# A change to a kernel

A Trainium2 kernel in raw Bass. Each change is traced through the code before it is run; then its result is given, and at the end why.

## The inputs

From the reference program:

~~~python
D_MODEL = 1024
BATCH = 1
SEQ = 256
DEPTH = 1
N_MIXERS = 4
NORM_EPS = 1e-6
NEG_INF = -1e30
F32 = jnp.float32
MOBA_HEADS = 16
MOBA_HEAD_DIM = D_MODEL // MOBA_HEADS
MOBA_BLOCK = 256
MOBA_TOPK = 3
MOBA_Q_CHUNK = 16
RWKV_HEAD_DIM = 64
RWKV_HEADS = D_MODEL // RWKV_HEAD_DIM
RWKV_DECAY_LORA = 64
RWKV_AAA_LORA = 64
RWKV_GATE_LORA = 160
RWKV_GN_EPS = 64e-5
RWKV_N_MIX = 6
SSD_D_INNER = 2 * D_MODEL
SSD_HEAD_DIM = 64
SSD_HEADS = SSD_D_INNER // SSD_HEAD_DIM
SSD_GROUPS = 4
SSD_STATE = 128
SSD_CONV = 4
SSD_CHUNK = 128
SSD_CONV_DIM = SSD_D_INNER + 2 * SSD_GROUPS * SSD_STATE
SSD_IN_DIM = SSD_D_INNER + SSD_CONV_DIM + SSD_HEADS
SSD_NORM_EPS = 1e-5
CONF_KERNEL = 31
CONF_LN_EPS = 1e-5
D_FF = 2816
FFN_CONV = 3
HEAD_DIM = 64
N_SB_HEADS = 8
N_FOX_HEADS = 8
SB_WIDTH = N_SB_HEADS * HEAD_DIM
FOX_WIDTH = N_FOX_HEADS * HEAD_DIM
MIX_WIDTH = SB_WIDTH + FOX_WIDTH
IN_WIDTH = 3 * SB_WIDTH + 3 * FOX_WIDTH + N_FOX_HEADS
BLOCK_Q = 128
N_MOD = 9
EPS = 1e-6
def setup_inputs(seed=0):
    out = dict(first_inputs(seed))
    for name, value in second_inputs(seed + 1).items():
        if name != "x":
            out[name + "_2"] = value
    return out
def setup_inputs(seed=0):
    import zlib
    import numpy as np
    out = dict(_drawn_inputs(seed))
    spreads = {}
    factors = {'norm_mix': 6.647,
     'norm_ffn': 3.605,
     'ffn_conv_b': 6.878,
     'b_mod_2': 3.667,
     'g_ffn1_2': 6.365,
     'g_mix_2': 4.587,
     'g_q_2': 8.0,
     'g_k_2': 8.0,
     'g_ffn2_2': 7.975}
    for name, (base, spread) in spreads.items():
        noise = np.random.default_rng([zlib.crc32(name.encode()), seed]).standard_normal(out[name].shape)
        drawn = base * np.exp(spread * noise) if base else spread * noise
        out[name] = jnp.asarray(drawn.astype(out[name].dtype))
    for name, factor in factors.items():
        out[name] = (out[name] * factor).astype(out[name].dtype)
    return out
~~~

## The kernel

This version passes the check below. Parts that the changes do not touch are left out, as marked.

~~~python
from contextlib import ExitStack
import numpy as np
import concourse.bass as bass
from concourse import mybir
ALU = mybir.AluOpType
ACT = mybir.ActivationFunctionType
F32 = mybir.dt.float32
F32R = mybir.dt.float32r
BF16 = mybir.dt.bfloat16
AX_X = mybir.AxisListType.X
P = 128
S = 256
D = 1024
KD = D // P
FF = 2816
KF = FF // P
C = 256
KS = 8
SA = S + 2
EPS = 1e-6
NEG = -1e30
NCOL = P + 4 * 44 + 8 + 1
VEC = ("norm_mix", "norm_ffn", "norm_final", "g_ffn1_2", "g_mix_2", "g_ffn2_2", "b_mod_2")
VC = {name: 8 * i for i, name in enumerate(VEC)}
LAST_AGE = 5
LAG = 1
RAW = 3
SPL = 3
MR = 3
NMU = 72
PAD_H = 168
RAW_GROUPS = {"up2": 4, "qkv3": 3, "up4": 4}
RAW_OF = {"up2": 0, "qkv3": 1, "up4": 2}
LATE_OF = {"up1": 0, "up2": 1, "qkv3": 2, "up4": 3}
S_BANKS = (4, 5, 1, 3)
HALVES = ("qkv1", "o1", "qkv3", "o3")
NORM_BANK, T_BANK, O_BANK = 4, 6, 7
NORM_OF = {"qkv1": 0, "up1": 1, "up2": 2, "qkv3": 3, "up4": 4}
FFN_OF = {"up1": 0, "down1": 0, "up2": 1, "down2": 1, "up4": 2, "down4": 2}
NEXT_NORM = {"o1": "up1", "down1": "up2", "down2": "qkv3", "o3": "up4"}
def slab_table(a):
    def slabs_of(tag, w, k_tiles, cols, width=C):
        found = []
        for c0 in cols:
            for k0 in range(0, k_tiles, KS):
                nk = min(KS, k_tiles - k0)
                src = w[k0 * P:(k0 + nk) * P, c0:c0 + width].rearrange("(k p) c -> p k c", p=P)
                found.append((tag, c0, k0, nk, k0 + nk == k_tiles, width, src))
        return found
    def pairs(tags, ws, k_tiles, cols):
        return [s for c0 in cols for tag, w in zip(tags, ws) for s in slabs_of(tag, w, k_tiles, [c0])]
    def o_slabs(w):
        cut = []
        for lo_k, hi_k in ((0, 6), (6, 8)):
            for c0 in (0, C):
                src = w[lo_k * P:hi_k * P, c0:c0 + C].rearrange("(k p) c -> p k c", p=P)
                cut.append(("o", c0, lo_k, hi_k - lo_k, hi_k == KD, C, src))
        return cut + slabs_of("o", w, KD, range(0, D, C))[2:]
    up, down, w_in = a["ffn_w_up"][0], a["ffn_w_down"][0], a["w_in_2"][0]
    allc = range(0, D, C)
    phases = [
        ("qkv1", slabs_of("qkv", a["moba_w_qkv"][0], KD, [c + h for c in range(0, D, C) for h in (0, D, 2 * D)])),
        ("o1", o_slabs(a["moba_w_o"][0])),
        ("up1", pairs(("cg", "cu"), (up[:, 0:FF], up[:, FF:2 * FF]), KD, range(0, FF, C))),
        ("down1", slabs_of("down", down, KF, allc)),
        ("up2", pairs(("g", "u"), (a["w1_gate_2"][0], a["w1_up_2"][0]), KD, range(0, FF, C))),
        ("down2", slabs_of("down", a["w1_down_2"][0], KF, allc)),
        ("qkv3", slabs_of("f", w_in, KD, [2976], 104)
         + slabs_of("qkv", w_in, KD, [0, 512, 1024, 1536, 2048, 2560, 256, 768, 1280, 1792, 2304, 2816])),
        ("o3", o_slabs(a["w_o_2"][0])),
        ("up4", pairs(("g", "u"), (a["w2_gate_2"][0], a["w2_up_2"][0]), KD, range(0, FF, C))),
        ("down4", slabs_of("down", a["w2_down_2"][0], KF, allc)),
    ]
    return [(ph,) + s for ph, ss in phases for s in ss]
MOD_STEPS = {
# ... lines 76 to 79 left out
def qkv_base(ph, c0):
    return c0 // P if ph == "qkv1" else QKV3_TILE[c0 // 512 * 512] + (c0 % 512) // P
class Steps:
    def __init__(self):
        self.list, self.place, self.count = [], {}, {}
    def put(self, kind, *key):
        n = self.count.get(kind, 0) + 1
        self.count[kind] = n
        self.place[(kind,) + key] = n
        self.list.append((kind,) + key)
    def nth(self, kind, *key):
        return self.place[(kind,) + key]
class Plan:
    def __init__(self, slabs):
        self.slabs = slabs
        self.st = st = Steps()
        self.chunk_done = {}
        self.groups = []
        self.heads = []
        self.group_of = {}
        self.first_of = {}
        self.w_of = {}
        self.unnormed = set()
        self.lay()
    def lay(self):
        slabs, st = self.slabs, self.st
        todo, offered, rounded = [], {}, []
        def offer(i, k_end=None):
            if i >= len(slabs):
                return
            nk = slabs[i][4]
            for k in range(offered.get(i, 0), nk if k_end is None else min(nk, k_end), 2):
                todo.append((i, k // 2, k + 2 >= nk))
                offered[i] = k + 2
        def lower():
            i, q, final = rounded.pop(0)
            st.put("lo", i, q)
            if final:
                st.put("load", i + RAW)
        def fill(n=1, force=False):
            for _ in range(min(n, len(todo) - (0 if force else LAG))):
                i, q, final = todo.pop(0)
                st.put("hi", i, q)
                rounded.append((i, q, final))
                if len(rounded) > 1:
                    lower()
        def fill_through(i):
            while todo and todo[0][0] <= i:
                fill(1, force=True)
            while rounded and rounded[0][0] <= i:
                lower()
        offer(0)
        for n in range(KD):
            st.put("ain", "qkv1", n)
            if n % 2:
                fill(1, force=True)
                lower()
                st.put("sq", "qkv1", n // 2)
# ... lines 138 to 145 left out
        def mod_step():
            u = mod["u"]
            c, kt = divmod(u, 8)
            if u >= NMU:
                return
            mod["u"] = u + 1
            st.put("mod", u)
            if kt == 7:
                st.put("modout", c)
        def pend():
# ... lines 156 to 187 left out
        def enter():
            n = len(self.heads)
            self.heads += [waiting.pop(0), waiting.pop(0)]
            flight.append([n, 0])
            advance(n, 0)
        def attend():
            for pair in flight:
                pair[1] += 1
            if flight and flight[0][1] == LAST_AGE:
                advance(*flight.pop(0))
            old = list(flight)
            if waiting and (not flight or flight[-1][1] > 1):
                enter()
            for pair in old:
                advance(*pair)
# ... lines 203 to 206 left out
        def evict(g):
            ph, tag, c0 = self.groups[g]
            if tag == "qkv":
                st.put("evict", g, 0)
                base = qkv_base(ph, c0)
                if ph == "qkv3" and (4 <= base < 8 or 12 <= base < 16):
                    pending.append(("qkn", ph, base))
                if base >= 16:
# ... lines 215 to 249 left out
        for i, (ph, tag, c0, k0, nk, last, width, _) in enumerate(slabs):
# ... lines 251 to 268 left out
            fill_through(i)
            for kt in range(nk):
                kg = k0 + kt
                while tag == "o" and kg not in o_ready:
                    if not flight and not waiting:
                        pend()
                    attend()
                if deferred and kt == 2:
                    st.put("norm", norm)
                    if norm == "up2":
                        scaling.extend(range(KD))
                    evict(deferred.pop())
                    if ph in RAW_GROUPS:
                        ready.extend(range(KD))
                st.put("mm", i, kt)
                if ready and not deferred and (kt % 2 == 0 or ph == "qkv3") and (i > self.first_of[ph] + 1 or kt > 3):
                    n = ready.pop(0)
                    st.put("latey", ph, n)
                    if n:
                        st.put("latelo", ph, n - 1)
                    if n == KD - 1:
                        st.put("latelo", ph, n)
                if scaling and kt % 4 == 3 and i > 56:
                    st.put("xscale", scaling.pop(0))
                if kt % 2 == 1:
                    done += 1
                    self.chunk_done[i, kt // 2] = done
                    offer(i + SPL, kt + 1)
                    if i > 0:
                        fill(1)
                    attend()
                if kt == 3:
                    pend()
                if i == 2 and kt == 6:
                    st.put("ccol")
                if kt == 3:
                    for _ in range(MOD_STEPS[ph](i)):
                        mod_step()
            offer(i + SPL)
            if last:
                assert g == len(self.groups)
                self.groups.append((ph, tag, c0))
                group += 1
                if first and tag not in ("o", "down", "cg"):
                    deferred.append(g)
                else:
# ... lines 315 to 326 left out
    def __init__(self, eng):
        self.eng, self.seen = eng, {}
    def wait_ge(self, sem, value):
        if value > 0 and self.seen.get(sem.name, 0) < value:
            self.eng.wait_ge(sem, value)
            self.seen[sem.name] = value
def build_program(nc, a, out):
    with ExitStack() as ctx:
        def sb(name, shape, dt=F32):
            return ctx.enter_context(nc.sbuf_tensor(name, shape, dt))
        def sem(name):
            return ctx.enter_context(nc.semaphore(name))
        banks = [ctx.enter_context(nc.psum_tensor(f"bank{i}", [P, 512], F32)) for i in range(8)]
# ... lines 340 to 342 left out
        XT = sb("XT", [P, KD, S])
        sb("pad_a", [P, 48])
        A = sb("A", [P, KD, 2, S], F32R)
        Ahi, Alo = A[:, :, 0, :], A[:, :, 1, :]
        with ExitStack() as scope:
            ca = scope.enter_context(nc.sbuf_tensor("ca", [P, 4, S], F32))
            hb = scope.enter_context(nc.sbuf_tensor("hb", [P, 2, S], F32))
            B = scope.enter_context(nc.sbuf_tensor("B", [P, KD, 2, SA], F32R))
        Bhi, Blo = B[:, :, 0, :], B[:, :, 1, :]
        QKV = sb("QKV", [P, 24, S])
# ... lines 353 to 357 left out
        tmp = sb("tmp", [P, 4, S])
        identf = sb("identf", [P, P])
        meanf = sb("meanf", [P, P])
        blk = sb("blk", [P, P])
        upn = sb("upn", [P, P])
# ... lines 363 to 383 left out
        with ExitStack() as scope:
            Hhi = scope.enter_context(nc.sbuf_tensor("Hhi", [P, KF, S], F32R))
            Hlo = scope.enter_context(nc.sbuf_tensor("Hlo", [P, KF, S], F32R))
# ... lines 387 to 389 left out
        FA = sb("FA", [P, 4, S], F32R)
        FB = sb("FB", [P, 4, S], F32R)
# ... lines 392 to 404 left out
        s_evicted = sem("s_evicted")
# ... lines 406 to 408 left out
        s_sq, s_acc, s_sums, s_ln, s_root = sem("s_sq"), sem("s_acc"), sem("s_sums"), sem("s_ln"), sem("s_root")
# ... lines 410 to 435 left out
        nth_evicted = {g: k + 1 for k, g in enumerate(g for g in range(len(groups)) if g not in by_silu)}
        res_g = {g: k + 1 for k, g in enumerate(g for g, x in enumerate(groups) if x[1] in ("o", "down"))}
        last_slab = {g: i for i, g in plan.group_of.items()}
        qkv_group = {(ph, qkv_base(ph, c0) + j): g for g, (ph, tag, c0) in enumerate(groups) if tag == "qkv" for j in range(2)}
        NORMS = ("qkv1", "up1", "up2", "qkv3", "up4")
        SHIFTED = {"up2": 1, "qkv3": 2, "up4": 3}
        ROOT_OF = {"qkv1": 1, "up1": 2, "up2": 3, "qkv3": 5, "up4": 6}
        SHIFT_OF = {"up2": (0, 1, "g_ffn1_2"), "qkv3": (3, 4, "g_mix_2"), "up4": (6, 7, "g_ffn2_2")}
        GATE_OF = {"down2": (2, 0.5), "o3": (5, 1.0), "down4": (8, 0.5)}
        HCOL_OF = {"down2": 1, "o3": 2, "down4": 3}
        def halved(g):
            return groups[g][0] in HALVES and g not in unnormed
        def at(g, i, c0=0, c1=S):
            if halved(g):
                return banks[2 * (g % 2)][:, i * S + c0:i * S + c1]
            return banks[2 * (g % 2) + i][:, c0:c1]
        def head_bank(n):
            return banks[S_BANKS[n % 4]]
        def chunk_of_group(g):
            i = last_slab[g]
            return plan.chunk_done[i, slabs[i][4] // 2 - 1]
        def res_group(ph, n):
            return next(g for g, x in enumerate(groups) if x[0] == ph and x[1] in ("o", "down") and x[2] // P in (n, n - 1))
        def emptied(need, g):
            if g in by_silu:
                need.wait_ge(s_silu, 2 * silu_g[g])
            elif g >= 0:
                need.wait_ge(s_evicted, nth_evicted[g])
        BEFORE = {"up1": "o1", "up2": "down1", "qkv3": "down2", "up4": "o3"}
        def heads_tiles(n):
            kind, ph, h = heads[n]
            return h // 2, 64 * (h % 2)
# ... lines 468 to 471 left out
            def load(i):
                if i >= len(slabs):
                    return
                nk, width, src = slabs[i][4], slabs[i][6], slabs[i][7]
                if i >= RAW:
                    q = (slabs[i - RAW][4] + 1) // 2 - 1
                    need.wait_ge(s_wlo, nth("lo", i - RAW, q))
                sp.dma_start(raw[:, i % RAW, 0:nk, 0:width], src).then_inc(s_raw[i % RAW], 16)
            def mod_load(u):
                if u >= NMU:
                    return
                need.wait_ge(s_msum, u - MR + 1)
                sp.dma_start(mring[:, u % MR, :], a["w_mod"][:, u, :]).then_inc(s_mring[u % MR], 16)
            def store(n):
                g = res_group("down4", n)
                if n % 2 == 0:
                    need.wait_ge(s_xeven, res_g[g])
                else:
                    emptied(need, g)
                sp.dma_start(out[:, n, :], XT[:, n, :]).then_inc(s_out[n // 2], 16)
# ... lines 492 to 509 left out
        def _(pool):
            need = Once(pool)
            made = [0]
            def put(t, value):
                need.wait_ge(s_const, made[0])
                pool.memset(t, value).then_inc(s_const, 1)
                made[0] += 1
            def keep(t, pattern, op, fill, mult):
                need.wait_ge(s_const, made[0])
                pool.affine_select(out=t, in_=t, compare_op=op, fill=fill, base=0, pattern=pattern,
                                   channel_multiplier=mult).then_inc(s_const, 1)
                made[0] += 1
            put(identf[:, :], 0.0)
            keep(identf[:, :], [[-1, P]], ALU.not_equal, 1.0, 1)
            put(meanf[:, :], 1.0 / D)
            put(identb[:, :], 0.0)
            keep(identb[:, :], [[-1, P]], ALU.not_equal, 1.0, 1)
# ... lines 527 to 536 left out
            def spread_f():
                last = plan.first_of["qkv3"] - 1
                pool.wait_ge(s_chunk, plan.chunk_done[last, slabs[last][4] // 2 - 1])
                pool.memset(FA[:, :, :].bitcast(F32), 1.0).then_inc(s_fset, 1)
                pool.memset(FB[:, :, :].bitcast(F32), 1.0).then_inc(s_fset, 1)
                pool.wait_ge(s_fset, 2)
                pool.wait_ge(s_fsplit, 2)
                for h in range(8):
                    i, r0 = h // 2, 64 * (h % 2)
                    for q in range(2):
                        pool.dma_start(FA[r0 + q:r0 + q + 1, i, :], fr[96 + h:97 + h, q, :]).then_inc(s_fmove, 16)
                        pool.dma_start(FB[r0 + 2 + q:r0 + 3 + q, i, :], fr[96 + h:97 + h, 2 + q, :]).then_inc(s_fmove, 16)
# ... lines 549 to 553 left out
        def _(act):
# ... lines 555 to 557 left out
            def exp_ln():
                if table[0] != "exp_ln":
                    act.add_instruction(mybir.InstLoadActFuncSet(
                        name=nc.get_next_instruction_name(), engine=mybir.EngineType.Activation, act_func_set_id=6))
                    table[0] = "exp_ln"
            def silu():
                if table[0] != "silu":
                    act.add_instruction(mybir.InstLoadActFuncSet(
                        name=nc.get_next_instruction_name(), engine=mybir.EngineType.Activation, act_func_set_id=18))
                    table[0] = "silu"
# ... lines 568 to 571 left out
            def weights(i, q):
                width, k0, k1 = slabs[i][6], 2 * q, 2 * q + 2
                if i == 0:
                    need.wait_ge(s_first[q], 16)
                else:
                    need.wait_ge(s_raw[i % RAW], 16 * (i // RAW + (i % RAW > 0)))
                need.wait_ge(s_chunk, plan.chunk_done.get((i - SPL, q), 0))
                act.activation(whi[:, i % SPL, k0:k1, 0:width], raw[:, i % RAW, k0:k1, 0:width], ACT.Copy).then_inc(s_whi, 1)
            def x_here(ph, n):
                if ph == "qkv1":
                    need.wait_ge(s_x[n // 2], 16)
                    return
                g = res_group(BEFORE[ph], n)
                if n % 2 == 0:
                    need.wait_ge(s_xeven, res_g[g])
                else:
                    emptied(need, g)
            def a_in(ph, n):
                x_here(ph, n)
                if ph == "qkv1":
                    need.wait_ge(s_vec, 16)
                    g = vec[:, VC["norm_mix"] + n:VC["norm_mix"] + n + 1]
                else:
                    need.wait_ge(s_gcol, SHIFTED[ph])
                    g = gcol[:, n:n + 1]
                o = Bhi if ph in RAW_OF else Ahi
                act.activation(o[:, n, 0:S], XT[:, n, :], ACT.Copy, scale=g).then_inc(s_ahi, 1)
# ... lines 599 to 621 left out
            def norm_columns():
                need.wait_ge(s_fcol0, 1)
                need.wait_ge(s_eps, 2)
                exp_ln()
                act.activation(fcol[:, :], fcol[:, :], ACT.Ln, bias=epsc[:, 0:1]).then_inc(s_fcol0, 1)
                need.wait_ge(s_fcol0, 2)
                act.activation(fcol[:, :], fcol[:, :], ACT.Exp, scale=0.5).then_inc(s_fcol, 1)
            def root(o, src, e):
                need.wait_ge(s_root, ln[0])
                act.activation(lnb[:, :], src, ACT.Ln, bias=epsc[:, e:e + 1]).then_inc(s_ln, 1)
                ln[0] += 1
                need.wait_ge(s_ln, ln[0])
                act.activation(o, lnb[:, :], ACT.Exp, scale=-0.5).then_inc(s_root, 1)
            def norm(ph):
                b = banks[NORM_BANK]
                exp_ln()
                need.wait_ge(s_eps, 2)
                need.wait_ge(s_sums, NORMS.index(ph) + 1)
                if ph == "up2":
                    root(Rr[:, 0, :], b[:, S:2 * S], 1)
                    root(Rr[:, 1, :], b[:, 0:S], 0)
                else:
                    root(Rr[:, 0, :], b[:, 0:S], 0)
                if ph in ("up1", "up2", "up4"):
                    silu()
            def late_hi(ph, n):
                need.wait_ge(s_latey, 8 * LATE_OF[ph] + n + 1)
                if ph == "up1":
                    act.activation(Ahi[:, n, :], yb[:, n % 4, :], ACT.Copy).then_inc(s_ahi, 1)
                else:
                    sh = 8 * SHIFT_OF[ph][0] + n
                    act.activation(Ahi[:, n, :], yb[:, n % 4, :], ACT.Identity, bias=modT[:, sh:sh + 1]).then_inc(s_nhi, 1)
            def shift_hi(ph):
                need.wait_ge(s_shcopy, SHIFTED[ph])
                act.activation(Bhi[:, :, S:SA], shb[:, :, :], ACT.Copy).then_inc(s_shhi, 1)
            def condition():
                need.wait_ge(s_cond, 16)
                silu()
                act.activation(cact[:, :], cact[:, :], ACT.Silu).then_inc(s_cact, 1)
            def evict(g, part):
# ... lines 662 to 675 left out
                elif tag == "qkv":
                    base = qkv_base(ph, c0)
                    if ph == "qkv3" and (4 <= base < 8 or 12 <= base < 16):
                        emptied(need, g)
                        if nth("qkn", base) > 1:
# ... lines 681 to 712 left out
            def hidden_hi(g):
                ph, tag, c0 = groups[g]
                n = 2 * (c0 // C)
                need.wait_ge(s_h0, pair_g[g])
                act.activation(Hhi[:, n, :], hb[:, 0, :], ACT.Copy).then_inc(s_hhi, 1)
                if tag == "cu":
                    need.wait_ge(s_h1, pair_g[g])
                else:
                    emptied(need, g)
                act.activation(Hhi[:, n + 1, :], hb[:, 1, :], ACT.Copy).then_inc(s_hhi, 1)
            def first_passes(n):
                first_pass(n)
                first_pass(n + 1)
# ... lines 726 to 749 left out
            def turned(n):
                i = n % 4
                need.wait_ge(s_tpe, t_use["turn", n] + 1)
                if n >= 4:
                    need.wait_ge(s_val, n // 2 - 1)
                act.activation(W8[:, 2 * i + 1, :], banks[T_BANK][:, 0:3 * P], ACT.Copy).then_inc(s_w, 1)
            def later(n):
                i = n % 4
                exp_ln()
                need.wait_ge(s_lsum, stick[n])
                act.activation(W8[:, 2 * i + 1, :], W8[:, 2 * i, :], ACT.Exp).then_inc(s_w, 1)
            def values(n):
                f = heads[n][2] // 2
                need.wait_ge(s_val, n // 2 + 1)
                act.activation(Ohi[:, f, :], banks[O_BANK][:, 0:S], ACT.Copy).then_inc(s_ohi, 1)
            def v_turned(ph, tile):
                need.wait_ge(s_tpe, t_use["vturn", ph, tile] + 1)
                c = (tile - 16) * P
                src = banks[T_BANK][:, 0:2 * S].rearrange("p (a c) -> p a c", a=2)
                act.activation(Vn[:, :, c:c + S], src, ACT.Copy).then_inc(s_vn, 1)
            def qk_norm(base):
                k = nth("qkn", base)
                lb = tmp[:, 2:4, :].rearrange("p a b -> p (a b)")
                exp_ln()
                need.wait_ge(s_eps, 1)
                need.wait_ge(s_tpe, t_use["qkn", base] + 1)
                need.wait_ge(s_qkn, k - 1)
                act.activation(lb, banks[T_BANK][:, :], ACT.Ln, bias=epsc[:, 0:1], scale=1.0 / 64).then_inc(s_qln, 1)
                need.wait_ge(s_qln, k)
                act.activation(lb, lb, ACT.Exp, scale=-0.5).then_inc(s_qr, 1)
# ... lines 780 to 786 left out
        def _(dve):
# ... lines 788 to 791 left out
            def weights(i, q):
                width, k0, k1 = slabs[i][6], 2 * q, 2 * q + 2
                hi, lo = whi[:, i % SPL, k0:k1, 0:width], wlo[:, i % SPL, k0:k1, 0:width]
                need.wait_ge(s_whi, nth("hi", i, q))
                dve.tensor_tensor(lo, raw[:, i % RAW, k0:k1, 0:width], hi.bitcast(F32), ALU.subtract).then_inc(s_wlo, 1)
            def a_in(ph, n):
                g = vec[:, VC["norm_mix"] + n:VC["norm_mix"] + n + 1] if ph == "qkv1" else gcol[:, n:n + 1]
                need.wait_ge(s_ahi, 8 * NORM_OF[ph] + n + 1)
                hi, lo = (Bhi, Blo) if ph in RAW_OF else (Ahi, Alo)
                dve.scalar_tensor_tensor(out=lo[:, n, 0:S], in0=XT[:, n, :], scalar=g, in1=hi[:, n, 0:S].bitcast(F32),
                                         op0=ALU.mult, op1=ALU.subtract).then_inc(s_alo, 1)
            def norm_columns():
                f0 = VC["norm_final"]
                need.wait_ge(s_vec, 16)
                dve.tensor_tensor(fcol[:, :], vec[:, f0:f0 + 8], vec[:, f0:f0 + 8], ALU.mult).then_inc(s_fcol0, 1)
            def add_squares(ph, q):
                if q == 0 or (ph == "up1" and q == 3):
                    return
                for j in range(2 if ph == "up2" else 1):
                    need.wait_ge(s_sq, sq_index[ph, q, j])
                    need.wait_ge(s_acc, acc_index[ph, q, j] - 1)
                    dve.tensor_tensor(acc[:, j, :, :], acc[:, j, :, :], sq[:, :, :], ALU.add).then_inc(s_acc, 1)
            def have_r(ph):
                need.wait_ge(s_root, ROOT_OF[ph])
# ... lines 816 to 831 left out
            def late_lo(ph, n):
                y, hi, lo = yb[:, n % 4, :], Ahi[:, n, :].bitcast(F32), Alo[:, n, :]
                if ph == "up1":
                    need.wait_ge(s_ahi, 8 + n + 1)
                    dve.tensor_tensor(lo, y, hi, ALU.subtract).then_inc(s_alo, 1)
                else:
                    sh = 8 * SHIFT_OF[ph][0] + n
                    need.wait_ge(s_nhi, 8 * RAW_OF[ph] + n + 1)
                    dve.scalar_tensor_tensor(out=lo, in0=y, scalar=modT[:, sh:sh + 1], in1=hi,
                                             op0=ALU.add, op1=ALU.subtract).then_inc(s_nlo, 1)
# ... lines 842 to 858 left out
            def gates(ph):
                cs, scl = GATE_OF[ph]
                need.wait_ge(s_mod, cs + 1)
                dve.tensor_scalar(hcol[:, :], modT[:, 8 * cs:8 * cs + 8], 1.0, scl, ALU.add, ALU.mult).then_inc(s_hcol, 1)
            def first_columns():
                scale_q()
                norm_columns()
            def scale_q():
                need.wait_ge(s_rest, 16)
                dve.tensor_scalar(gqk[:, 0:4], gqk[:, 0:4], 0.125, None, ALU.mult).then_inc(s_gq, 1)
            def mod_dot(u):
                w = mring[:, u % MR, :]
                need.wait_ge(s_mring[u % MR], 16 * (u // MR + 1))
                need.wait_ge(s_cact, 1)
                dve.scalar_tensor_tensor(out=w, in0=w, scalar=1.0, in1=cact[:, :], op0=ALU.mult, op1=ALU.mult,
                                         accum_out=msum[:, u:u + 1]).then_inc(s_msum, 1)
            def mod_out(c):
                bm = VC["b_mod_2"] + 8 * c
                need.wait_ge(s_msum, 8 * c + 8)
                dve.tensor_tensor(modT[:, 8 * c:8 * c + 8], msum[:, 8 * c:8 * c + 8], vec[:, bm:bm + 8], ALU.add).then_inc(s_mod, 1)
            def scale_x(n):
                g = res_group("down1", n)
                need.wait_ge(s_root, ROOT_OF["up2"] + 1)
                need.wait_ge(s_alo, 16 + n + 1)
                need.wait_ge(s_latey, 8 * LATE_OF["up2"] + n + 1)
                need.wait_ge(s_acc, acc_index["up2", 3, 1])
                f0 = VC["norm_final"] + n
                dve.scalar_tensor_tensor(out=XT[:, n, :], in0=XT[:, n, :], scalar=vec[:, f0:f0 + 1], in1=Rr[:, 1, :],
                                         op0=ALU.mult, op1=ALU.mult).then_inc(s_xscaled, 1)
# ... lines 888 to 929 left out
                                out=y[:, part:S], in0=at(g, i, 0, S - part), scalar=cvec[:, 2 - part, c:c + 1],
                                in1=y[:, part:S], op0=ALU.mult, op1=ALU.add)
                            if part == 1:
                                ins.then_inc(s_conv1, 1)
                        if part == 2:
                            ins.then_inc(s_evicted, 1)
                    elif part == 3 and tag == "cu":
                        emptied(need, g)
                        need.wait_ge(s_hlo, 2 * pair_g[g] - 2)
                        for i in range(2):
                            need.wait_ge(s_silu, 2 * silu_g[g - 1] - 1 + i)
                            ins = dve.tensor_tensor(hb[:, i, :], ca[:, 2 + i, :], ca[:, i, :], ALU.mult)
                            if i == 0:
                                ins.then_inc(s_h0, 1)
                            else:
                                ins.then_inc(s_h1, 1)
                    elif part == 4:
                        hidden_lo(g)
                elif g in by_silu:
                    pass
                elif tag == "g":
                    have_r(ph)
                    for i in range(2):
                        dve.tensor_tensor(ca[:, i, :], at(g, i), Rr[:, 0, :], ALU.mult).then_inc(s_scaled, 1)
                    need.wait_ge(s_silu, 2 * silu_g[g] - 2)
                    for i in range(2):
                        ins = dve.tensor_copy(bcol[:, i:i + 1], at(g, i, S, S + 1))
                    ins.then_inc(s_evicted, 1)
                elif tag == "u" and g not in unnormed:
                    if part == 0:
                        need.wait_ge(s_hlo, 2 * pair_g[g] - 2)
                        for i in range(2):
                            need.wait_ge(s_silu, 2 * silu_g[g - 1] - 1 + i)
                            ins = dve.tensor_tensor(hb[:, i, :], at(g, i), ca[:, i, :], ALU.mult)
                            if i == 0:
                                ins.then_inc(s_h0, 1)
                            else:
                                ins.then_inc(s_evicted, 1)
                    elif part == 4:
                        hidden_lo(g)
                elif tag == "u":
                    if part == 0:
                        have_r(ph)
                        for i in range(2):
                            dve.tensor_tensor(ca[:, 2 + i, :], at(g, i), Rr[:, 0, :], ALU.mult).then_inc(s_scaled, 1)
                    elif part == 1:
                        need.wait_ge(s_hlo, 2 * pair_g[g] - 2)
                        for i in range(2):
                            need.wait_ge(s_scaled, 2 * mul_g[g] - 1 + i)
                            need.wait_ge(s_silu, 2 * silu_g[g - 1] - 1 + i)
                            ins = dve.scalar_tensor_tensor(out=hb[:, i, :], in0=ca[:, 2 + i, :], scalar=at(g, i, S, S + 1),
                                                           in1=ca[:, i, :], op0=ALU.add, op1=ALU.mult)
                            if i == 0:
                                ins.then_inc(s_h0, 1)
                            else:
                                ins.then_inc(s_evicted, 1)
                    else:
                        hidden_lo(g)
                else:
                    gate = ph if ph in GATE_OF else None
                    if gate:
                        need.wait_ge(s_hcol, HCOL_OF[gate])
                    for i in range(2):
                        n = c0 // P + i
                        x, b = XT[:, n, :], at(g, i)
                        if ph == "o1":
                            need.wait_ge(s_x[n // 2], 16)
                            need.wait_ge(s_alo, n + 1)
                            need.wait_ge(s_acc, acc_index["qkv1", 3, 0])
                        elif ph == "down1":
                            need.wait_ge(s_latey, n + 1)
                        elif ph == "down2":
                            need.wait_ge(s_xscaled, n + 1)
                        elif ph == "o3":
                            need.wait_ge(s_latey, 8 * LATE_OF["qkv3"] + n + 1)
                            need.wait_ge(s_alo, 24 + n + 1)
                            need.wait_ge(s_acc, acc_index["qkv3", 3, 0])
                        else:
                            need.wait_ge(s_latey, 8 * LATE_OF["up4"] + n + 1)
                            need.wait_ge(s_alo, 32 + n + 1)
                            need.wait_ge(s_acc, acc_index["up4", 3, 0])
                        if not gate:
                            ins = dve.tensor_tensor(x, b, x, ALU.add)
                        else:
                            ins = dve.scalar_tensor_tensor(out=x, in0=b, scalar=hcol[:, n:n + 1], in1=x,
                                                           op0=ALU.mult, op1=ALU.add)
                        if i == 0:
                            ins.then_inc(s_xeven, 1)
                        else:
                            ins.then_inc(s_evicted, 1)
            def hidden_lo(g):
                n = 2 * (groups[g][2] // C)
                for i in range(2):
                    need.wait_ge(s_hhi, 2 * pair_g[g] - 1 + i)
                    dve.tensor_tensor(Hlo[:, n + i, :], hb[:, i, :], Hhi[:, n + i, :].bitcast(F32), ALU.subtract).then_inc(s_hlo, 1)
            def evict_f(g):
                p = slice(96, 104)
                x, y, F = tmp[p, 0, :], tmp[p, 1, :], tmp[p, 2, :]
                have_r("qkv3")
                dve.tensor_tensor(x, at(g, 0)[p, :], Rr[p, 0, :], ALU.mult).then_inc(s_f1, 1)
                need.wait_ge(s_f1, 1)
                dve.tensor_scalar(x, x, at(g, 0, S, S + 1)[p, :], None, ALU.add).then_inc(s_f1, 1)
                need.wait_ge(s_f1, 2)
                need.wait_ge(s_rest, 16)
                dve.tensor_scalar(x, x, bfc[p, 0:1], None, ALU.add).then_inc(s_f1, 1)
                need.wait_ge(s_f2, 3)
                dve.scalar_tensor_tensor(out=x, in0=x, scalar=0.0, in1=y, op0=ALU.min, op1=ALU.subtract).then_inc(s_f3, 1)
                need.wait_ge(s_f3, 1)
                dve.tensor_tensor_scan(F, x, x, 0.0, ALU.add, ALU.bypass).then_inc(s_f3, 1)
                need.wait_ge(s_f4, 1)
                dve.tensor_tensor(fr[p, 1, :], F, fr[p, 0, :].bitcast(F32), ALU.subtract).then_inc(s_evicted, 1)
                emptied(need, g)
                for q in range(2):
                    dve.tensor_scalar(fr[p, 2 + q, :], fr[p, q, :].bitcast(F32), -1.0, None, ALU.mult).then_inc(s_fsplit, 1)
            def peaks(n):
                if heads[n][0] != "sb":
                    peak(n)
                    peak(n + 1)
            def peak(n):
                b = head_bank(n)
                m = rs[:, n % 4, 0:2]
                need.wait_ge(s_scores, n + 1)
                if n >= 4 and n - 4 in soft:
                    need.wait_ge(s_scale, soft[n - 4])
                dve.tensor_reduce(m[:, 0:1], b[:, 0:S], AX_X, ALU.max, negate=True)
                dve.tensor_reduce(m[:, 1:2], b[:, S:3 * P], AX_X, ALU.max, negate=True).then_inc(s_max, 1)
            def scales(n):
                scale(n)
                scale(n + 1)
            def scale(n):
                i = n % 4
                s, p = rs[:, i, 2:4], W8[:, 2 * i, :]
                need.wait_ge(s_exp, soft[n])
                dve.reciprocal(s, s).then_inc(s_inv, 1)
                need.wait_ge(s_inv, soft[n])
                dve.tensor_scalar(p[:, 0:S], p[:, 0:S], s[:, 0:1], None, ALU.mult)
                dve.tensor_scalar(p[:, S:3 * P], p[:, S:3 * P], s[:, 1:2], None, ALU.mult).then_inc(s_scale, 1)
            def stick_sums(n):
                stick_sum(n)
                stick_sum(n + 1)
            def stick_sum(n):
                i, k = n % 4, stick[n]
                z, lb, spl = head_bank(n)[:, 0:3 * P], W8[:, 2 * i, :], W8[:, 2 * i + 1, :]
                need.wait_ge(s_stick, 3 * k)
                need.wait_ge(s_val, n // 2 - 1)
                dve.scalar_tensor_tensor(out=spl, in0=z, scalar=0.0, in1=lb, op0=ALU.max, op1=ALU.add).then_inc(s_sp, 1)
                need.wait_ge(s_sp, k)
                dve.scalar_tensor_tensor(out=lb, in0=z, scalar=0.0, in1=lb, op0=ALU.min, op1=ALU.subtract).then_inc(s_lb, 1)
            def later(n):
                lb = W8[:, 2 * (n % 4), :]
                need.wait_ge(s_tpe, t_use["later", n] + 1)
                need.wait_ge(s_lb, stick[n])
                dve.tensor_tensor(lb, lb, banks[T_BANK][:, 0:3 * P], ALU.add).then_inc(s_lsum, 1)
            def values(n):
                f = heads[n][2] // 2
                need.wait_ge(s_ohi, nth("values", n))
                dve.tensor_tensor(Olo[:, f, :], banks[O_BANK][:, 0:S], Ohi[:, f, :].bitcast(F32), ALU.subtract).then_inc(s_olo, 1)
            def qk_norm(base):
                need.wait_ge(s_qr, nth("qkn", base))
                need.wait_ge(s_gq, 1)
                for n in (base, base + 1):
                    q = QKV[:, n, :]
                    gi = n - 4 if n < 8 else n - 8
                    ins = dve.scalar_tensor_tensor(out=q, in0=q, scalar=gqk[:, gi:gi + 1], in1=tmp[:, 2 + n % 2, :],
                                                   op0=ALU.mult, op1=ALU.mult)
                ins.then_inc(s_qkn, 1)
            part_of = {"lo": weights, "ain": a_in, "sq": add_squares, "latey": late_y, "latelo": late_lo, "modul": modulate,
                       "hcol": gates, "gq": first_columns, "mod": mod_dot, "modout": mod_out, "xscale": scale_x, "evict": evict,
                       "scores": peaks, "scale": scales, "stsum": stick_sums, "later": later, "values": values, "qkn": qk_norm}
            for step in st.list:
                if step[0] in part_of:
                    part_of[step[0]](*step[1:])
        @block.tensor
        def _(pe):
            need = Once(pe)
            def here(tag, ph, kg, g):
                if tag == "o":
                    need.wait_ge(s_olo, (0 if ph == "o1" else 8) + kg + 1)
                    return Ohi[:, kg, :], Olo[:, kg, :], S
                if tag == "down":
                    need.wait_ge(s_hlo, KF * FFN_OF[ph] + kg + 1)
                    return Hhi[:, kg, :], Hlo[:, kg, :], S
                if g in unnormed:
                    need.wait_ge(s_alo, 8 * NORM_OF[ph] + kg + 1)
                    need.wait_ge(s_ashift, SHIFTED[ph])
                    return Bhi[:, kg, :], Blo[:, kg, :], SA
                if ph in RAW_OF:
                    need.wait_ge(s_nlo, 8 * RAW_OF[ph] + kg + 1)
                else:
                    need.wait_ge(s_alo, 8 * NORM_OF[ph] + kg + 1)
                return Ahi[:, kg, :], Alo[:, kg, :], S
            def multiply(i, kt):
                ph, tag, c0, k0, nk, last, width, _ = slabs[i]
                g = plan.group_of[i]
                kg = k0 + kt
                need.wait_ge(s_wlo, nth("lo", i, kt // 2))
                xh, xl, ncol = here(tag, ph, kg, g)
                if kg == 0:
                    emptied(need, g - 2)
                slab = i - plan.first_of[ph]
                if kt == 0 and (tag == "down" and slab == 0 or ph[:2] == "up" and slab and slab % 4 == 0):
                    pe.matmul(banks[NORM_BANK][:, 511:512], meanf[:, :], meanf[:, 0:1], start=True, stop=True)
                for j in range(1 if tag == "f" else 2):
                    m = 104 if tag == "f" else P
                    hi = whi[:, i % SPL, kt, j * P:j * P + m]
                    lo = wlo[:, i % SPL, kt, j * P:j * P + m]
                    o = at(g, j, 0, ncol)[0:m, :]
                    pe.matmul(o, hi, xh, start=kg == 0 and not (j and halved(g)), stop=False)
                    pe.matmul(o, hi, xl, start=False, stop=False)
                    ins = pe.matmul(o, lo, xh, start=False, stop=last and kt == nk - 1 and (j == 1 or not halved(g)))
                if kt % 2 == 1:
                    ins.then_inc(s_chunk, 1)
            def norm(ph):
                b = banks[NORM_BANK]
                need.wait_ge(s_const, n_const)
                late = ph == "up1"
                for j in range(2 if ph == "up2" else 1):
                    need.wait_ge(s_acc, acc_index[ph, 2 if late else 3, j])
                    for t in range(2):
                        ins = pe.matmul(b[:, j * S:(j + 1) * S], meanf[:, :], acc[:, j, t, :], start=t == 0, stop=t == 1 and not late)
                if late:
                    need.wait_ge(s_sq, sq_index[ph, 3, 0])
                    for t in range(2):
                        ins = pe.matmul(b[:, 0:S], meanf[:, :], sq[:, t, :], start=False, stop=t == 1)
                ins.then_inc(s_sums, 1)
            def scores(n):
                kind, ph, h = heads[n]
                f = h // 2
                emptied(need, max(qkv_group[ph, f], qkv_group[ph, 8 + f]))
                need.wait_ge(s_const, n_const)
                for m in (n - 4, n - 3):
                    if m in soft:
                        need.wait_ge(s_exp, soft[m])
                    elif m in stick:
                        need.wait_ge(s_lb, stick[m])
                if kind == "fox":
                    need.wait_ge(s_qkn, max(nth("qkn", f // 2 * 2), nth("qkn", 8 + f // 2 * 2)))
                    need.wait_ge(s_fmove, 16 * 32)
                pair = [(head_bank(n + e), QKV[64 * e:64 * e + 64, f, :], QKV[64 * e:64 * e + 64, 8 + f, :]) for e in range(2)]
                if kind == "sb":
                    for o0, o1, k0, q0 in ((P, 3 * P, 0, 0), (0, P, P, P)):
                        for b, q, k in pair:
                            pe.matmul(b[:, o0:o1], k[:, k0:k0 + P], q[:, q0:S], start=q0 == 0, stop=False)
                    for b, q, k in pair:
                        ins = pe.matmul(b[:, 0:S], identb[:, :], negs[:, :].unsqueeze(1).broadcast_to([P, 2, P]), start=False, stop=True)
                        ins.then_inc(s_scores, 1)
                    return
                for o0, o1, q0 in ((0, S, P), (S, 3 * P, 0)):
                    for b, q, k in pair:
                        pe.matmul(b[:, o0:o1], q[:, q0:q0 + P], k[:, 0:o1 - o0], start=o0 == 0, stop=False)
                if kind == "fox":
                    i = (h - 8) // 2
                    for o0, o1, q0 in ((0, S, P), (S, 3 * P, 0)):
                        for e in range(2):
                            r = slice(64 * e, 64 * e + 4)
                            pe.matmul(pair[e][0][:, o0:o1], FA[r, i, q0:q0 + P], FB[r, i, 0:o1 - o0], start=False, stop=False)
                for b, q, k in pair:
                    ins = pe.matmul(b[:, P:3 * P], identb[:, :], negb[:, :].unsqueeze(1).broadcast_to([P, 2, P]), start=False, stop=True)
                    ins.then_inc(s_scores, 1)
            def turn(n):
                b, p = banks[T_BANK], W8[:, 2 * (n % 4), :]
                need.wait_ge(s_scale, soft[n])
                t_free("turn", n)
                for j, o in enumerate((2, 0, 1)):
                    ins = pe.transpose(b[:, o * P:(o + 1) * P], p[:, j * P:(j + 1) * P], identf[:, :])
                ins.then_inc(s_tpe, 1)
            def t_free(*step):
                k = t_use[step]
                if k:
                    was = next(s for s, u in t_use.items() if u == k - 1)
                    if was[0] == "vturn":
                        need.wait_ge(s_vn, nth(*was))
                    elif was[0] == "qkn":
                        need.wait_ge(s_qln, nth(*was))
                    elif was[0] == "later":
                        need.wait_ge(s_lsum, stick[was[1]])
                    else:
                        need.wait_ge(s_w, plan.w_of[was[1]])
            def later(n):
                b, spl = banks[T_BANK], W8[:, 2 * (n % 4) + 1, :]
                need.wait_ge(s_sp, stick[n])
                t_free("later", n)
                pe.matmul(b[:, 0:3 * P], upn[:, :], spl, start=True, stop=False)
                pe.matmul(b[:, S:3 * P], negf[:, :], spl[:, 0:P], start=False, stop=True).then_inc(s_tpe, 1)
            def values(n):
                kind, ph, h = heads[n]
                need.wait_ge(s_w, max(plan.w_of[n], plan.w_of[n + 1]))
                need.wait_ge(s_vn, nth("vturn", ph, 16 + h // 4 * 2))
                need.wait_ge(s_olo, nth("values", n) - 1)
                for t, o0, w0, w1 in ((0, 0, P, 3 * P), (1, P, 0, P)):
                    for e in range(2):
                        o, w = banks[O_BANK][64 * e:64 * e + 64, o0:S], W8[:, 2 * ((n + e) % 4) + 1, w0:w1]
                        ins = pe.matmul(o, Vn[:, t, (h + e) * 64:(h + e) * 64 + 64], w, start=t == 0, stop=t == 1)
                ins.then_inc(s_val, 1)
            def v_turn(ph, tile):
                b = banks[T_BANK]
                emptied(need, qkv_group[ph, tile])
                need.wait_ge(s_const, n_const)
                t_free("vturn", ph, tile)
                for i in range(2):
                    for h in range(2):
                        c = h * S + i * P
                        ins = pe.transpose(b[:, c:c + P], QKV[:, tile + i, h * P:(h + 1) * P], identf[:, :])
                ins.then_inc(s_tpe, 1)
            def qk_norm(base):
                need.wait_ge(s_qsq, nth("qkn", base))
                t_free("qkn", base)
                pe.matmul(banks[T_BANK][:, :], blk[:, :], tmp[:, 0:2, :].rearrange("p a b -> p (a b)"), start=True,
                          stop=True).then_inc(s_tpe, 1)
            part_of = {"mm": multiply, "norm": norm, "scores": scores, "turn": turn, "later": later,
                       "values": values, "vturn": v_turn, "qkn": qk_norm}
            for step in st.list:
                if step[0] in part_of:
                    part_of[step[0]](*step[1:])
_INS = ['ffn_w_up', 'ffn_w_down', 'moba_w_qkv', 'moba_w_o', 'w1_gate_2', 'w1_up_2', 'w1_down_2',
        'w_in_2', 'w_o_2', 'w2_gate_2', 'w2_up_2', 'w2_down_2']
def layout(inputs):
    arrays = {name: np.ascontiguousarray(inputs[name]) for name in _INS}
    arrays["xT"] = np.ascontiguousarray(np.asarray(inputs["x"])[0].T.reshape(KD, P, S).transpose(1, 0, 2))
    arrays["w_mod"] = np.ascontiguousarray(np.asarray(inputs["w_mod_2"])[0].T.reshape(NMU, P, D).transpose(1, 0, 2))
    arrays["cond"] = np.ascontiguousarray(np.broadcast_to(np.asarray(inputs["c_2"]).reshape(1, D), (P, D)))
    cols = np.zeros((P, NCOL), np.float32)
    cols[:, 0:P - 8] = np.concatenate([np.asarray(inputs[n]).reshape(-1, P) for n in VEC]).T
    for i in range(3):
        cols[:, P + 44 * i:P + 44 * (i + 1)] = np.asarray(inputs["ffn_conv_w"])[0, i].reshape(44, P).T
    cols[:, P + 132:P + 176] = np.asarray(inputs["ffn_conv_b"])[0].reshape(44, P).T
    cols[:, P + 176:P + 180] = np.asarray(inputs["g_q_2"]).reshape(4, P).T
    cols[:, P + 180:P + 184] = np.asarray(inputs["g_k_2"]).reshape(4, P).T
    cols[96:104, P + 184] = np.asarray(inputs["b_f_2"]).reshape(8)
    arrays["cols"] = cols
    return arrays
def kernel(**inputs):
    import concourse.bacc as _bacc
    from concourse import mybir as _mybir
    from concourse.bass_utils import run_bass_kernel_spmd as _run
    nc = _bacc.Bacc("TRN2", target_bir_lowering=False, num_devices=1)
    arrays = layout(inputs)
    aps = {name: nc.dram_tensor(f"in_{name}", v.shape, _mybir.dt.from_np(v.dtype), kind="ExternalInput").ap()
           for name, v in arrays.items()}
    out = nc.dram_tensor("out_0", (P, KD, S), _mybir.dt.float32, kind="ExternalOutput").ap()
    build_program(nc, aps, out)
    r = _run(nc, [{f"in_{name}": v for name, v in arrays.items()}], core_ids=[0])
    y = np.asarray(r.results[0]["out_0"]).reshape(P, KD, S)
    return np.ascontiguousarray(y.transpose(1, 0, 2).reshape(1, KD * P, S).transpose(0, 2, 1))
~~~

## The check

Each version is built for the chip and then run in the instruction-level simulator with its race detector on. The run must end, and the outputs must be finite and agree with the reference within bounds. A version can fail by a data race, a semaphore race, a deadlock, NaN or inf, wrong values, a read of memory that it has not written, or a refusal by the build. The simulator fills memory that was never written with NaN and refuses most reads of bytes that still belong to an earlier tile. The race detector takes semaphore waits and drains, with what follows from them, as order. Queue order serves between TensorE's matmuls and transposes, except in the row-tile case below; on another engine it does not order a compute instruction's write after an earlier compute instruction's read, whatever the distance. It also counts as data races, when nothing orders them, two engines on one PSUM bank and 32-partition quadrant, reads included; two matmuls from different row tiles of one tiling mode into one bank and quadrant; and two Pool instructions in which different Q7 cores both read or both write the same 16 partitions, the cores being counted from each operand's start partition. A wait on an engine's compute instruction covers its earlier compute instructions. Most reads of SBUF or PSUM bytes last written under another tensor's name are refused, padding included.

## Change 1, to the kernel above

~~~diff
--- before.py
+++ after.py
@@ -1127,8 +1127,8 @@
                 if kg == 0:
                     emptied(need, g - 2)
                 slab = i - plan.first_of[ph]
-                if kt == 0 and (tag == "down" and slab == 0 or ph[:2] == "up" and slab and slab % 4 == 0):
-                    pe.matmul(banks[NORM_BANK][:, 511:512], meanf[:, :], meanf[:, 0:1], start=True, stop=True)
+                if kt == 0 and (tag == "down" and slab == 0 or ph[:2] == "up" and slab in (2, 4, 12)):
+                    pe.transpose(banks[NORM_BANK][:, 3 * P:4 * P], identf[:, :], identf[:, :])
                 for j in range(1 if tag == "f" else 2):
                     m = 104 if tag == "f" else P
                     hi = whi[:, i % SPL, kt, j * P:j * P + m]
~~~

### Trace

1. One hunk, in the tensor `multiply`.
 - The condition changes for "up" phases: from nonzero multiples of 4 to `slab in (2, 4, 12)`. "down" slab 0 is kept.
 - The instruction changes from a one-column matmul at bank 4 column 511 (`meanf`) to `pe.transpose(banks[NORM_BANK][:, 3 * P:4 * P], identf, identf)`, writing bank 4 columns 384:512. No semaphore is added.

2. Legality. `identf` is [128,128] F32 in SBUF and the output is 128 F32 columns in one bank. `turn` uses the same operand form. `identf` comes from Pool constants, and PE waited `s_const, n_const` in earlier norms and scores. This closes.

3. Are sums damaged? Bank 4 holds the norm sums, and scores in columns 0:384 when n%4==0. `norm` restarts each half with `start=t == 0`, and its matmuls finish a half before the next starts. TensorE matmuls complete in program order, so cleared written-bits harm no open group there. No open group is harmed; what remains is who else reads bank 4.

4. Slab numbers: qkv1 has 12 slabs, o1 6, up1 22, down1 12, so up2 starts at slab 52. Its first group is "g", outside the ("o", "down", "cg") exclusion, and is deferred. Norm is placed in slab 53 at kt==2. The new trip is slab 54, kt 0.

5. Readers for up2 on ScalarE: `root(Rr[:, 0, :], b[:, S:2 * S], 1)`, then `root(Rr[:, 1, :], b[:, 0:S], 0)`. The first ends with `s_root` at 3, since `ROOT_OF["up2"]` is 3. The second waits `s_root` ≥ 3, reads bank 4 with Ln, and ends at 4. Does anything PE awaits before the slab 54 transpose imply that second Ln?

6. `emptied(need, g - 2)` names up2 group 0. `RAW_GROUPS["up2"]` is 4, so groups 0 to 3 take the unnormed path, and group 0's shift column is what the DVE "g" branch copies to `bcol`. That branch calls `have_r(ph)`, only `s_root` ≥ 3, multiplies, waits `s_silu` ≥ `2 * silu_g[g] - 2` (earlier activations, not its own), copies and increments `s_evicted`. The second Ln is released by the same value 3. No order follows.

7. `here` for group 2 waits `s_alo` and `s_ashift`. These belong to the raw B operand and its shift, which slabs 52 and 53 already needed; slab 53 kt 0 ran before norm. Nothing here covers root 4.

8. The `s_wlo` wait for (54, 0) could close it, if hi(54,0) sat behind norm on ScalarE. Counting the todo list:
 - The o1 slabs have nk 6,6,2,2,8,8. After slab 12 one chunk remains, after 13 two, after 14 five, after 15 eight. Up1 then starts slab 18 with all chunks of 19 and 20, and from slab 20 on each slab i with one chunk of i+2.
 - In down1 (8,8,6) slab 51 starts with 53(1). It fills three and offers four of slab 54, so slab 52 starts with 54(2).
 - Slab 53 starts with 55(2). At kt 1 it puts hi(55,2); at kt 2 norm and evict; hi(54,0), hi(54,1) and lo(54,0) were put in slab 51.
 So hi(54,0) precedes norm. DVE's lo(54,0) waits only on that hi. The late steps, which might carry a longer wait, begin at kt 4. The wait does not close it.

9. Hence the transpose at slab 54 is unordered with the second Ln. The columns differ (384:512 against 0:256), yet both touch bank 4 in all four quadrants. The Trainium skill's page "PSUM — Partial Sum Buffer" says a TensorE write and a ScalarE read on one bank and quadrant collide even at disjoint columns.

10. Slab 4 was safe: slab 3 waits for group 1 ("u"), whose eviction waits `s_silu` of group 0, issued on ScalarE behind both roots. A wait covers earlier instructions, so trips 4 and 12 close.

11. Other phases. Up4 slab 2 follows group 0's `have_r("up4")`, ≥ 6, and up4 has one root, so its Ln is complete. Up1 also has one root, and its operands are made from the normalised `yb`, awaited through `s_alo`. Down slab 0 lies behind completed groups.

12. Left out, partly: evict, pend, late_y, squares and the construction of `by_silu`. The printed "g" branch settles group 0. No deadlock source is added, since no wait changed. The forecast is a PSUM bank conflict in up2 slab 2, between PE's transpose and ScalarE's Ln of the second root.

Verdict before the run: it fails with a data race (chance of passing: 8 in 100).

### Result

The version failed with a data race.

~~~text
PsumBankConflict: PSUM bank conflict (core 0): PE WRITE(bank4) and the earlier Activation READ(bank4) both use PSUM bank 4, partitions 0-31, and nothing orders them: the earlier instruction is Activation instruction #418 and engine PE is only synchronized with Activation instructions through #417.
Prior Instruction I-1380 : ACT Activation wait:S[s_root]>=3 out=[dt.float32@lnb_set:[[256, 128], [1, 256]]] in=[dt.float32@bank4_set:[[512, 128], [1, 256]], dt.float32@epsc_set:[[2, 128], [1, 1]], 1, 0] func=ActivationFunctionType.Ln  update:S[s_ln]++1
Current Instruction I-8083 :  PE Matmult wait:S[s_evicted]>=43 out=[dt.float32@bank4_set+384:[[512, 128], [1, 128]]] in=[dt.float32@identf_set:[[128, 128], [1, 128]], dt.float32@identf_set:[[128, 128], [1, 128]]] start_tensor_calc=True stop_tensor_calc=True is_transpose=True tile_size=(128, 128) tile_position=(0, 0) 
~~~

## Trying a fix

Steps 5 to 9 found this fault: I-1380, Activation #418, is up2's second Ln, released by `s_root` 3; I-8083 is slab 54's transpose, whose `s_evicted` 43 reaches only #417. PE must wait for `s_root` 4 before its first up2 transpose.

~~~diff
--- before.py
+++ after.py
@@ -1129,4 +1129,6 @@
                 slab = i - plan.first_of[ph]
                 if kt == 0 and (tag == "down" and slab == 0 or ph[:2] == "up" and slab in (2, 4, 12)):
+                    if ph == "up2":
+                        need.wait_ge(s_root, ROOT_OF["up2"] + 1)
                     pe.transpose(banks[NORM_BANK][:, 3 * P:4 * P], identf[:, :], identf[:, :])
                 for j in range(1 if tag == "f" else 2):
~~~

The fourth `s_root` increment comes from the Exp that waits for the second Ln, so the transpose follows both bank reads. ScalarE's roots need only sums that PE produced in slab 53, before this wait, so no cycle is visible. The increments are serialised by `root`, which leaves no semaphore race. A hidden reader in a left-out part, or another phase's slab 2, is the remaining risk, and it looks small. Chance of passing: 93 in 100.

The patched version passed the check.

The run confirms that the wait for `s_root` 4 orders up2's transposes in bank 4, and that no deadlock or second fault follows; the patched version was not run on a chip. The patch cures the fault and keeps all of change 1. It gives up overlap with the second Exp; `s_ln` >= 4 would cover the Ln alone. "need only sums" is too narrow: `norm` also waits `s_eps` >= 2.

## Why change 1 failed

The deciding rule is that two engines on one PSUM bank and quadrant need order whatever columns they touch. It is in the message and in the Trainium skill's "PSUM — Partial Sum Buffer", which reports `PSUM_COLLISION` and mostly wrong reads. Before the change the first dummy write of up2 came at slab 4, behind group 1's eviction and so likely behind both roots. A chip can be harmed if the two overlap in time (not run).

The trace in hindsight. Steps 5, 6 and 9 decided it, and they hold. The slab table (52 for the start of up2) and the root values 3 and 4 hold on recount. The message bears out step 8's conclusion: no weight wait covered the second Ln. Step 8's early steady state, step 6's unnormed groups and step 10's order of the group 0 activation lean on lines left out in part. Step 11's closing of up1 leans on `late_y`; the first report stopped at one conflict, but the patched version keeps the same slabs and bank 4, adds a wait in up2 alone, and passed, which bears out step 11.

To carry over. When a dummy PE write into a PSUM bank is moved earlier, find the earlier reads and writes by other engines in that bank and the quadrants written, and check that a wait already made covers the last of them on each engine, not merely the first of two reads that share a semaphore. Disjoint columns give no protection; disjoint quadrants do.
